# A change to a kernel

A Trainium2 kernel in Tile. Each change is traced through the code before it is run; then its result is given, and at the end why.

## The inputs

From the reference program:

~~~python
D_MODEL = 1024
BATCH = 1
SEQ = 1024
DEPTH = 1
CHUNK = 64
LEFT_CHUNKS = 8
BAND = (LEFT_CHUNKS + 1) * CHUNK
ATT_HEADS = 8
ATT_HEAD_DIM = 64
ATT_WIDTH = ATT_HEADS * ATT_HEAD_DIM
MAX_REL_DIST = 128
SGU_CHUNK = 128
SGU_GROUPS = 4
SGU_WIDTH = 512
SGU_GROUP_DIM = SGU_WIDTH // SGU_GROUPS
N_BRANCHES = 2
IN_WIDTH = 3 * ATT_WIDTH + 2 * SGU_WIDTH + N_BRANCHES * D_MODEL
D_FF = -(-(8 * D_MODEL) // (3 * 256)) * 256
EPS = 1e-6
kernel_name = "hybrid_chunk_attn_sgu_block"
_first_inputs = setup_inputs
_narrow_inputs = setup_inputs
~~~

The reference program's inputs, by name, type and shape:

~~~text
x: float32 [1, 1024, 1024]
norm_mix: float32 [1, 1024]
w_in: float32 [1, 1024, 4608]
att_rel_bias: float32 [1, 8, 257]
sgu_norm_gain: float32 [1, 512]
sgu_norm_bias: float32 [1, 512]
sgu_w: float32 [1, 4, 128, 128]
sgu_b: float32 [1, 4, 128]
w_br_att: float32 [1, 512, 1024]
w_br_sgu: float32 [1, 512, 1024]
b_gate: float32 [1, 2, 1024]
w_out: float32 [1, 1024, 1024]
norm_ffn: float32 [1, 1024]
w_ffn_in: float32 [1, 1024, 5632]
w_ffn_out: float32 [1, 2816, 1024]
norm_final: float32 [1024]
~~~

## The kernel

This version passes the check below.

~~~python
from contextlib import ExitStack
import numpy as np
import concourse.bass as bass
import concourse.tile as tile
from concourse import mybir
from concourse._compat import with_exitstack
from concourse.masks import make_identity
F32 = mybir.dt.float32
F32R = mybir.dt.float32r
AF = mybir.ActivationFunctionType
OP = mybir.AluOpType
P = 128
D = 1024
S = 1024
KB = D // P
HALF = 512
NT = S // P
HEADS = 8
DH = 64
PAIRS = HEADS // 2
BANDT = 5
GROUPS = 4
DFF = 2816
FB = DFF // P
CHUNKS = ((0, 8), (8, 14), (14, 18), (18, 22))
EPS = 1e-6
NEG = -1e30
GELU_A = 0.044715
GELU_C = 0.7978845608028654
@with_exitstack
def encoder_block(ctx: ExitStack, tc: tile.TileContext, xT, w_in, w_v, w_vs, w_att, w_sgu, w_out,
                  w_ffn_in, w_ffn_out, rel, sgu_wT, sgu_rows, sgu_b, vecs, out):
    nc = tc.nc
    PSUM = bass.MemoryType.PSUM
    const = ctx.enter_context(tc.tile_pool(name="const", bufs=1))
    slots = ctx.enter_context(tc.tile_pool(name="slots", bufs=36))
    wpool = ctx.enter_context(tc.tile_pool(name="wpool", bufs=2))
    tmps = ctx.enter_context(tc.tile_pool(name="tmps", bufs=5))
    small = ctx.enter_context(tc.tile_pool(name="small", bufs=4))
    dram = ctx.enter_context(tc.tile_pool(name="dram", bufs=1, space=bass.MemoryType.DRAM))
    mixer = ctx.enter_context(ExitStack())
    more = mixer.enter_context(tc.tile_pool(name="more", bufs=3))
    ps_d = ctx.enter_context(tc.tile_pool(name="ps_d", bufs=3, space=PSUM))
    banks = ctx.enter_context(ExitStack())
    ps_w = banks.enter_context(tc.tile_pool(name="ps_w", bufs=1, space=PSUM))
    ctx.enter_context(tc.manual_schedule())
    def slot(name, shape=(P, S), dt=F32, pool=slots):
        return pool.tile(list(shape), dt, name=name, tag="slot")
    def tmp(name, shape=(P, HALF), dt=F32):
        return tmps.tile(list(shape), dt, name=name, tag="tmp")
    psum = {"wide": ps_w, "dense": [ps_d], "n": 0}
    def dense_ps(name):
        pools = psum["dense"]
        psum["n"] += 1
        return pools[psum["n"] % len(pools)].tile([P, HALF], F32, name=name, tag="dense")
    def wide_ps(name, tag, shape=(P, S)):
        if psum["wide"] is None:
            return dense_ps(name)
        return psum["wide"].tile(list(shape), F32, name=name, tag=tag)
    units = []
    def block(name, src, cols, keep=None):
        units.append(dict(name=name, src=src, cols=cols, keep=keep))
        return units[-1]
    state = {"dma": 0, "split": 0}
    def two_slots(name, pool=slots):
        return [slot(f"{name}_{part}", dt=F32R, pool=pool) for part in ("hi", "lo")]
    def weight_parts(name, pool=wpool):
        return [pool.tile([P, D], F32R, name=f"{name}_{part}", tag=part) for part in ("hi", "lo")]
    def dma_to(n):
        while state["dma"] < min(n, len(units)):
            u = units[state["dma"]]
            u["raw"] = wpool.tile([P, u["cols"]], F32, name=u["name"] + "_raw", tag="raw")
            nc.sync.dma_start(u["raw"], u["src"])
            state["dma"] += 1
    def split_to(n):
        while state["split"] < min(n, len(units)):
            u = units[state["split"]]
            dma_to(state["split"] + 1)
            u["hi"], u["lo"] = (u["keep"] or weight_parts)(u["name"])
            u["hi"], u["lo"] = u["hi"][:, :u["cols"]], u["lo"][:, :u["cols"]]
            nc.scalar.copy(u["hi"], u["raw"])
            nc.gpsimd.tensor_tensor(out=u["lo"], in0=u["raw"], in1=u["hi"].bitcast(F32), op=OP.subtract)
            state["split"] += 1
    def begin(u):
        n = units.index(u)
        split_to(n + 1)
        dma_to(n + 3)
        split_to(n + 2)
    def split(dst, src, lo_engine=None):
        hi, lo = dst
        nc.scalar.copy(hi, src)
        (lo_engine or nc.gpsimd).tensor_tensor(out=lo, in0=src, in1=hi.bitcast(F32), op=OP.subtract)
    def passes(u, k, rhs):
        hi, lo = rhs
        wh, wl = u["hi"][:, k * P:(k + 1) * P], u["lo"][:, k * P:(k + 1) * P]
        return ((wh, hi), (wh, lo), (wl, hi))
    def half_unit(u, rhs, s, ps):
        kc = len(rhs)
        for k in range(kc):
            for i, (w, x) in enumerate(passes(u, k, rhs[k])):
                nc.tensor.matmul(ps, w, x[:, s], start=k == 0 and i == 0, stop=k == kc - 1 and i == 2)
                yield
    pending = []
    def late_ops(keep, n=None):
        while len(pending) > keep and n != 0:
            if next(pending[0], 0) == 0:
                pending.pop(0)
            elif n is not None:
                n -= 1
    def dense(u, rhs, evac):
        begin(u)
        for half in range(2):
            ps = dense_ps(f"{u['name']}_{half}")
            s = slice(half * HALF, (half + 1) * HALF)
            late_ops(1)
            yield from half_unit(u, rhs, s, ps)
            ops = evac(half, s, ps)
            if ops is not None:
                pending.append(ops)
    def drain(*gens):
        for g in gens:
            for _ in g:
                pass
    qw, kw, uw = {}, {}, {}
    for j in range(PAIRS):
        qw[j] = block(f"wq{j}", w_in[j], D)
        kw[j] = block(f"wk{j}", w_in[4 + j], D)
        if j == 0:
            vw = [block(f"wv{i}", w_v[i], D, keep=two_slots) for i in range(4)]
    for g in range(GROUPS):
        uw[g] = block(f"wu{g}", w_in[8 + g], D)
    gw = {}
    bw = {}
    for b, wb in enumerate((w_att, w_sgu)):
        for j in range(KB):
            gw[b, j] = block(f"wg{b}_{j}", w_in[12 + 8 * b + j], D)
            bw[b, j] = block(f"wb{b}_{j}", wb[j], HALF)
            if b == 0 and j == 1:
                vsw = [block(f"wvs{i}", w_vs[i], D, keep=lambda n, i=i: two_slots(n, late if i < 3 else more)) for i in range(4)]
    ow = [[block(f"wo{half}_{j}", w_out[j], D) for j in range(KB)] for half in range(2)]
    vec = const.tile([P, 40], F32, name="vec")
    nc.scalar.dma_start(vec, vecs)
    g_mix, g_ffn, g_fin, b_gate = vec[:, 0:8], vec[:, 8:16], vec[:, 16:24], vec[:, 24:40]
    ident = const.tile([P, P], F32, name="ident")
    make_identity(nc, ident)
    ones = const.tile([P, 1], F32, name="ones")
    nc.gpsimd.memset(ones, 1.0)
    minus_half = const.tile([P, NT], F32, name="minus_half")
    nc.gpsimd.memset(minus_half, -0.5)
    def inverse_rms(name, ss, n):
        a = small.tile([P, n], F32, name=name + "_a", tag="rms_a")
        y = small.tile([P, n], F32, name=name + "_y", tag="rms_y")
        t = small.tile([P, n], F32, name=name + "_t", tag="rms_t")
        nc.vector.tensor_scalar(a, ss, 1.0 / D, EPS, op0=OP.mult, op1=OP.add)
        return newton(y, a, t)
    def newton(y, a, t):
        nc.gpsimd.tensor_tensor(out=y, in0=a, in1=minus_half[:, :a.shape[1]], op=OP.pow)
        nc.vector.scalar_tensor_tensor(t, y, -0.5, y, op0=OP.mult, op1=OP.mult)
        nc.vector.tensor_tensor(out=t, in0=t, in1=a, op=OP.mult)
        nc.vector.scalar_tensor_tensor(y, t, 1.5, y, op0=OP.add, op1=OP.mult)
        return y
    def sum_features(name, acc, n, tag="v"):
        ps = wide_ps(name, tag, (P, HALF if tag == "v" else S))
        for i in range(n):
            nc.tensor.matmul(ps[:, i:i + 1], acc[:, i * P:(i + 1) * P], ones, start=True, stop=True)
        return ps[:, :n]
    def spread(cols, ps, n):
        for i in range(n):
            nc.tensor.transpose(ps[:, i * P:(i + 1) * P], cols[:, i:i + 1].to_broadcast([P, P]), ident)
    xg = []
    acc = slot("acc")
    def load_x(k):
        xk = slot(f"x{k}")
        nc.sync.dma_start(xk, xT[k * P:(k + 1) * P, :])
        hi, lo = slot(f"xh{k}", dt=F32R), slot(f"xl{k}", dt=F32R)
        xg.append((hi, lo))
        nc.scalar.activation(hi, xk, AF.Copy, scale=g_mix[:, k:k + 1])
        return xk
    def square_x(k, xk):
        hi, lo = xg[k]
        nc.vector.scalar_tensor_tensor(lo, xk, g_mix[:, k:k + 1], hi.bitcast(F32), op0=OP.mult, op1=OP.subtract)
        q = acc if k == 0 else slot(f"xq{k}")
        nc.scalar.activation(q, xk, AF.Square)
        if k:
            nc.vector.tensor_tensor(out=acc, in0=acc, in1=q, op=OP.add)
    def load_first(u, c0, c1):
        s = slice(c0, c1)
        if c0 == 0:
            for part in ("raw", "hi", "lo"):
                u[part] = wpool.tile([P, D], F32 if part == "raw" else F32R, name=u["name"] + part, tag=part)
        nc.sync.dma_start(u["raw"][:, s], u["src"][:, s])
        nc.scalar.copy(u["hi"][:, s], u["raw"][:, s])
        nc.gpsimd.tensor_tensor(out=u["lo"][:, s], in0=u["raw"][:, s], in1=u["hi"][:, s].bitcast(F32), op=OP.subtract)
    warm = small.tile([P, 1], F32, name="warm", tag="warm", bufs=1)
    nc.scalar.activation(warm, ones, AF.Square)
    x0 = load_x(0)
    load_first(qw[0], 0, 2 * P)
    load_first(kw[0], 0, 2 * P)
    square_x(0, x0)
    x1 = load_x(1)
    load_first(qw[0], 2 * P, D)
    load_first(kw[0], 2 * P, D)
    square_x(1, x1)
    state["dma"] = state["split"] = 2
    for k in range(2, KB):
        square_x(k, load_x(k))
        if k >= 6:
            split_to(k - 3)
    dma_to(6)
    split_to(6)
    first = [dense_ps("q0a"), dense_ps("q0b"), dense_ps("k0a"), wide_ps("k0b", "v", (P, HALF))]
    for k in range(KB):
        for i, u in enumerate((qw[0], kw[0])):
            for n, (w, x) in enumerate(passes(u, k, xg[k])):
                for half in range(2):
                    nc.tensor.matmul(first[2 * i + half], w, x[:, half * HALF:(half + 1) * HALF],
                                     start=k == 0 and n == 0, stop=k == KB - 1 and n == 2)
    ss = sum_features("ss1", acc, NT, "t")
    def project(ps, pieces, t):
        for k in range(KB):
            u, i = pieces[k // 2], k % 2
            wh, wl = (u[part][:, i * HALF:(i + 1) * HALF] for part in ("hi", "lo"))
            hi, lo = (x[:, t * P:(t + 1) * P] for x in xg[k])
            for n, (a, b) in enumerate(((hi, wh), (hi, wl), (lo, wh))):
                nc.tensor.matmul(ps, a, b, start=k == 0 and n == 0, stop=k == KB - 1 and n == 2)
                yield
    dma_to(6)
    split_to(6)
    v = [(slot(f"vh{i}", (P, 2, HALF), F32R), slot(f"vl{i}", (P, 2, HALF), F32R)) for i in range(NT // 2)]
    rstd = slot("rstd")
    rstd_tok = const.tile([P, NT], F32, name="rstd_tok")
    def head_operands(j):
        return {n: slot(f"{n}{j}", dt=F32R) for n in ("qa", "qb", "ka", "kb", "kl")}
    def q_evac(o):
        def evac(half, s, ps):
            t = tmp("qt")
            nc.vector.scalar_tensor_tensor(t, ps, DH ** -0.5, rstd[:, s], op0=OP.mult, op1=OP.mult)
            yield 1
            nc.scalar.copy(o["qa"][:DH, s], t[:DH])
            yield 1
            nc.scalar.copy(o["qb"][DH:, s], t[DH:])
            yield 1
            nc.gpsimd.tensor_tensor(out=o["qa"][DH:, s], in0=t[:DH], in1=o["qa"][:DH, s].bitcast(F32), op=OP.subtract)
            nc.gpsimd.tensor_tensor(out=o["qb"][:DH, s], in0=t[DH:], in1=o["qb"][DH:, s].bitcast(F32), op=OP.subtract)
        return evac
    def k_evac(o):
        def evac(half, s, ps):
            t = tmp("kt")
            nc.vector.tensor_tensor(out=t, in0=ps, in1=rstd[:, s], op=OP.mult)
            yield 1
            nc.scalar.copy(o["ka"][:DH, s], t[:DH])
            yield 1
            nc.scalar.copy(o["kb"][DH:, s], t[DH:])
            yield 1
            nc.vector.tensor_copy(o["ka"][DH:, s], o["ka"][:DH, s].bitcast(F32))
            yield 1
            nc.vector.tensor_copy(o["kb"][:DH, s], o["kb"][DH:, s].bitcast(F32))
            yield 1
            for n, r in (("ka", slice(0, DH)), ("kb", slice(DH, P))):
                nc.gpsimd.tensor_tensor(out=o["kl"][r, s], in0=t[r], in1=o[n][r, s].bitcast(F32), op=OP.subtract)
        return evac
    nc.vector.tensor_copy(rstd_tok, inverse_rms("rms1", ss, NT))
    qk = {0: head_operands(0)}
    for i in range(NT // 2):
        ps = wide_ps(f"v{i}", "st"[i % 2], (P, 2, HALF))
        for n in range(2):
            drain(project(ps[:, n], vw, 2 * i + n))
            if i == 0 and n == 0:
                ps2 = wide_ps("rstd1", "t")
                spread(rstd_tok, ps2, NT)
                nc.scalar.copy(rstd, ps2)
        if i:
            dma_to(6 + i)
            split_to(5 + i)
        if i == 0:
            for evac, tiles in ((q_evac(qk[0]), first[:2]), (k_evac(qk[0]), first[2:])):
                for half in range(2):
                    drain(evac(half, slice(half * HALF, (half + 1) * HALF), tiles[half]))
        for n in range(2):
            t = 2 * i + n
            hi, lo = (x[:, n] for x in v[i])
            nc.scalar.activation(hi, ps[:, n], AF.Copy, scale=rstd_tok[:, t:t + 1])
            nc.vector.scalar_tensor_tensor(lo, ps[:, n], rstd_tok[:, t:t + 1], hi.bitcast(F32),
                                           op0=OP.mult, op1=OP.subtract)
    att = [slot(f"att{j}", pool=more if j else slots) for j in range(PAIRS)]
    biases = {}
    band = BANDT * P
    def load_bias(h):
        b = apool.tile([P, band], F32, name=f"bias{h}", tag="bias", bufs=4)
        nc.sync.dma_start(b[:, 3 * P:], rel[h])
        nc.gpsimd.tensor_copy(b[:, :3 * P], b[:, 3 * P:3 * P + 1].to_broadcast([P, 3 * P]))
        nc.gpsimd.memset(b[DH:, :64], NEG)
        nc.gpsimd.memset(b[:DH, band - 64:], NEG)
        biases[h] = b
    steps = [(2 * j + n, (t + 4 * n) % NT) for j in range(PAIRS) for t in range(NT) for n in range(2)]
    live = {}
    def scores(i):
        h, t = steps[i]
        nb = min(t + 1, BANDT)
        w = nb * P
        k0 = (t + 1) * P - w
        o = qk[h // 2]
        q, k, r = ((o["qa"], o["ka"], slice(0, DH)), (o["qb"], o["kb"], slice(DH, P)))[h % 2]
        parts = 2 if nb == BANDT else 1
        c = w // parts
        ps = wide_ps(f"s{i}", "s", (P, 2, HALF))
        qs = slice(t * P, (t + 1) * P)
        for a in range(parts):
            ks = slice(k0 + a * c, k0 + (a + 1) * c)
            nc.tensor.matmul(ps[:, a, :c], q[:, qs], k[:, ks], start=True, stop=False)
            nc.tensor.matmul(ps[:, a, :c], q[r, qs], o["kl"][r, ks], start=False, stop=True)
        p = apool.tile([P, band], F32, name=f"p{i}", tag="p")
        low, tot, inv = (small.tile([P, 1], F32, name=f"{n}{i}", tag=n) for n in ("low", "tot", "inv"))
        bias = biases[h][:, band - w:]
        nc.vector.tensor_tensor_reduce(
            out=p[:, :w].rearrange("p (a c) -> p a c", a=parts), in0=ps[:, :parts, :c],
            in1=bias.rearrange("p (a c) -> p a c", a=parts), scale=-1.0, scalar=3e38,
            op0=OP.add, op1=OP.min, accum_out=low)
        live[i] = dict(p=p[:, :w], low=low, tot=tot, inv=inv, nb=nb)
    def exponents(i):
        e = live[i]
        nc.scalar.activation(e["p"], e["p"], AF.Exp, bias=e["low"], scale=-1.0, accum_out=e["tot"])
        nc.vector.reciprocal(e["inv"], e["tot"])
        nc.vector.tensor_scalar(e["p"], e["p"], e["inv"], None, op0=OP.mult)
    def turn(i):
        e = live[i]
        ps = wide_ps(f"t{i}", "t")
        for b in range(e["nb"]):
            nc.tensor.transpose(ps[:, b * P:(b + 1) * P], e["p"][:, b * P:(b + 1) * P], ident)
        w = e["nb"] * P
        hi, lo = (apool.tile([P, band], F32R, name=f"pt{n}{i}", tag=f"pt{n}") for n in "hl")
        nc.scalar.copy(hi[:, :w], ps[:, :w])
        nc.vector.tensor_tensor(out=lo[:, :w], in0=ps[:, :w], in1=hi[:, :w].bitcast(F32), op=OP.subtract)
        e["pt"] = (hi, lo)
    def values(i):
        h, t = steps[i]
        e = live.pop(i)
        hi, lo = e["pt"]
        ps = wide_ps(f"o{i}", "v", (P, HALF))[:DH, :P]
        nb = e["nb"]
        for b in range(nb):
            kt = t - nb + 1 + b
            vh, vl = (x[:, kt % 2, h * DH:(h + 1) * DH] for x in v[kt // 2])
            bs = slice(b * P, (b + 1) * P)
            for n, (x, y) in enumerate(((vh, hi), (vh, lo), (vl, hi))):
                nc.tensor.matmul(ps, x, y[:, bs], start=b == 0 and n == 0, stop=b == nb - 1 and n == 2)
        r = slice((h % 2) * DH, (h % 2) * DH + DH)
        nc.vector.tensor_copy(att[h // 2][r, t * P:(t + 1) * P], ps)
    def project_pair(j):
        qk[j] = head_operands(j)
        yield from dense(qw[j], xg, q_evac(qk[j]))
        yield from dense(kw[j], xg, k_evac(qk[j]))
    def gelu_ops(x):
        a = tmp("gelu")
        def cubic():
            nc.scalar.activation(a, x, AF.Square)
            yield 1
            nc.vector.tensor_scalar(a, a, GELU_A, 1.0, op0=OP.mult, op1=OP.add)
            yield 1
            nc.gpsimd.tensor_tensor(out=a, in0=a, in1=x, op=OP.mult)
            yield 1
        def rest(dst):
            nc.scalar.activation(a, a, AF.Tanh, scale=GELU_C)
            yield 1
            nc.vector.scalar_tensor_tensor(dst, a, 1.0, x, op0=OP.add, op1=OP.mult)
            yield 1
        return cubic, rest
    gu = []
    def project_u(g):
        gu.append(slot(f"gu{g}"))
        def evac(half, s, ps):
            x = tmp("ux")
            nc.vector.tensor_tensor(out=x, in0=ps, in1=rstd[:, s], op=OP.mult)
            yield 1
            cubic, rest = gelu_ops(x)
            yield from cubic()
            yield from rest(gu[g][:, s])
        yield from dense(uw[g], xg, evac)
    def take(gen, n):
        for _ in range(n):
            if next(gen, 0) == 0:
                return
    with tc.tile_pool(name="apool", bufs=2) as apool:
        load_bias(0)
        load_bias(1)
        filler = iter(())
        for i in range(len(steps) + 2):
            if i % (2 * NT) == 0 and i < len(steps):
                drain(filler)
                late_ops(0)
                j = i // (2 * NT) + 1
                filler = project_pair(j) if j < PAIRS else (x for g in range(GROUPS) for x in project_u(g))
            share = 8 if i < 2 or i >= len(steps) else 3 if j < PAIRS else 5
            if i < len(steps):
                if i % NT == 4 and j < PAIRS:
                    load_bias(2 * j + i // NT % 2)
                scores(i)
            take(filler, share)
            late_ops(0, 1)
            if 1 <= i <= len(steps):
                turn(i - 1)
            if i < len(steps):
                exponents(i)
            take(filler, share)
            late_ops(0, 1 if j < PAIRS else 2)
            if i >= 2:
                values(i - 2)
        drain(filler)
        late_ops(0)
    late = mixer.enter_context(tc.tile_pool(name="late", bufs=6))
    vh = []
    rows = slot("rows", (P, 2, HALF))
    nc.sync.dma_start(rows, sgu_rows.partition_broadcast(P))
    mix = slot("mix", (P, 2, GROUPS, P), pool=more)
    nc.sync.dma_start(mix[:, 0], sgu_wT)
    nc.sync.dma_start(mix[:, 1], sgu_b.partition_broadcast(P))
    for g in range(GROUPS):
        nc.gpsimd.affine_select(out=mix[:, 0, g], in_=mix[:, 0, g], pattern=[[1, P]], compare_op=OP.is_ge,
                                fill=0.0, base=0, channel_multiplier=-1)
    def gate_values():
        split_to(units.index(vsw[-1]) + 1)
        vh.extend(slot(f"vs{i}", (P, 2, HALF)) for i in range(NT // 2))
        agg = small.tile([P, NT, 2], F32, name="agg", tag="agg", bufs=1)
        scale = small.tile([P, NT], F32, name="lnr", tag="lnr", bufs=1)
        rest = {}
        def gelu_end(t):
            y = vh[t // 2][:, t % 2]
            drain(rest.pop(t)(y))
            stats = small.tile([P, 6], F32, name=f"stats{t}", tag="stats")
            nc.vector.bn_stats(stats, y)
            nc.vector.bn_aggr(agg[:, t], stats)
        def deviations(t0, n):
            a, s = (small.tile([P, n], F32, name=f"ln{x}{t0}", tag=f"ln{x}") for x in "as")
            r = scale[:, t0:t0 + n]
            nc.vector.tensor_scalar(a, agg[:, t0:t0 + n, 1], 0.25, EPS, op0=OP.mult, op1=OP.add)
            newton(r, a, s)
            nc.vector.tensor_scalar(r, r, 0.5, None, op0=OP.mult)
        def normalize(t):
            y = vh[t // 2][:, t % 2]
            nc.vector.scalar_tensor_tensor(y, y, agg[:, t, 0:1], rows[:, 0], op0=OP.subtract, op1=OP.mult)
            nc.vector.scalar_tensor_tensor(y, y, scale[:, t:t + 1], rows[:, 1], op0=OP.mult, op1=OP.add)
        for t in range(NT):
            ps = dense_ps(f"vs{t}")
            drain(project(ps, vsw, t))
            x = tmp("vsx")
            nc.scalar.activation(x, ps, AF.Copy, scale=rstd_tok[:, t:t + 1])
            cubic, rest[t] = gelu_ops(x)
            drain(cubic())
            if t:
                gelu_end(t - 1)
            if t == 4:
                deviations(0, 4)
            if t > 4:
                normalize(t - 5)
                after = units.index(vsw[-1]) + 1
                dma_to(after + t - 4)
                split_to(after + t - 5)
        normalize(3)
        yield 1
        gelu_end(NT - 1)
        yield 1
        deviations(4, 4)
        yield 1
        for t in range(4, NT):
            normalize(t)
            yield 1
    sgu = []
    def mix_positions(g):
        pair = two_slots(f"sgu{g}", late if g < 3 else more)
        sgu.append(pair)
        mp = wide_ps(f"mix{g}", "st"[g % 2], (P, NT, P))
        for t in range(NT):
            nc.tensor.matmul(mp[:, t], vh[t // 2][:, t % 2, g * P:(g + 1) * P], mix[:, 0, g], start=True, stop=True)
        for half in range(2):
            s = slice(half * HALF, (half + 1) * HALF)
            m = tmp("mixed")
            nc.vector.tensor_tensor(out=m.rearrange("p (n t) -> p n t", n=4), in0=mp[:, 4 * half:4 * half + 4],
                                    in1=mix[:, 1, g][:, None, :].to_broadcast([P, 4, P]), op=OP.add)
            nc.vector.scalar_tensor_tensor(m, m, 0.5, gu[g][:, s], op0=OP.mult, op1=OP.mult)
            split([d[:, s] for d in pair], m)
    attT = []
    for j in range(PAIRS):
        attT.append(two_slots(f"attT{j}"))
        split(attT[j], att[j], nc.vector)
    m0, merged = [], []
    def gate_evac(b, j, gate):
        def evac(half, s, ps):
            gate[half] = tmp("gate")
            nc.vector.tensor_tensor(out=gate[half], in0=ps, in1=rstd[:, s], op=OP.mult)
            nc.scalar.activation(gate[half], gate[half], AF.Sigmoid, bias=b_gate[:, 8 * b + j:8 * b + j + 1])
        return evac
    def branch_evac(b, j, gate):
        def evac(half, s, ps):
            if half == 0:
                m0.append(slot(f"m0_{j}")) if b == 0 else merged.append(two_slots(f"merged{j}"))
            if b == 0:
                nc.vector.tensor_tensor(out=m0[j][:, s], in0=ps, in1=gate[half], op=OP.mult)
                return
            last = j == KB - 1
            if last and half:
                split_to(units.index(ow[0][1]) + 1)
            m = tmp("merged")
            nc.vector.tensor_tensor(out=m, in0=ps, in1=gate[half], op=OP.mult)
            (nc.vector if last else nc.gpsimd).tensor_tensor(out=m, in0=m, in1=m0[j][:, s], op=OP.add)
            split([d[:, s] for d in merged[j]], m, nc.vector)
        return evac
    ending = iter(())
    for b, rhs in enumerate((attT, sgu)):
        for j in range(KB):
            gate = {}
            for n, _ in enumerate(dense(gw[b, j], xg, gate_evac(b, j, gate))):
                if n % 6 == 5:
                    next(ending, 0)
            drain(dense(bw[b, j], rhs, branch_evac(b, j, gate)))
            if b == 0 and j == 1:
                ending = gate_values()
                next(ending)
            if b == 0 and 2 <= j < 2 + GROUPS:
                mix_positions(j - 2)
    mixer.close()
    banks.close()
    ps_f = ctx.enter_context(tc.tile_pool(name="ps_f", bufs=5, space=PSUM))
    psum.update(wide=None, dense=[ps_d] * 3 + [ps_f] * 5, n=-1)
    ffn = ctx.enter_context(ExitStack())
    fpool = ffn.enter_context(tc.tile_pool(name="fpool", bufs=2))
    def ftmp(name):
        return fpool.tile([P, HALF], F32, name=name, tag="ftmp", bufs=6)
    h = []
    h_dram = dram.tile([KB, P, S], F32, name="h_dram")
    act_dram = dram.tile([FB, P, S], F32, name="act_dram")
    halves = (slice(0, HALF), slice(HALF, S))
    def add_squares(acc, x, first, engine):
        if first:
            nc.scalar.activation(acc, x, AF.Square)
            return
        q = tmp("sq")[:, :x.shape[1]]
        nc.scalar.activation(q, x, AF.Square)
        engine.tensor_tensor(out=acc, in0=acc, in1=q, op=OP.add)
    def residual(j):
        if j < KB:
            h.append(slot(f"h{j}"))
            nc.sync.dma_start(h[j], xT[j * P:(j + 1) * P, :])
    def operand(name):
        return [[slot(f"{name}{part}{i}", (P, 2, HALF), F32R) for i in range(2)] for part in "hl"]
    def put(name, k, src, lo_engine):
        split([x[k // 2][:, k % 2] for x in right[name]], src, lo_engine)
    right = {}
    exact = [slot(f"exact{i}", (P, 2, HALF)) for i in range(KB // 2)]
    def normed(k, s, bc, dst):
        nc.vector.scalar_tensor_tensor(dst, h[k][:, s], g_ffn[:, k:k + 1], bc, op0=OP.mult, op1=OP.mult)
    AHEAD = 4
    order = [(p, f) for f in range(AHEAD) for p in "12"]
    for f in range(FB):
        order += [("5", f)] * (f == 0 or f >= AHEAD) + [("6", f), ("3", f), ("7", f)]
        if f + 1 < AHEAD:
            order += [("5", f + 1), ("4", f)]
        elif f + 1 < FB:
            order += [("1", f + 1), ("4", f), ("2", f + 1)]
        else:
            order += [("4", f)]
    moving = {"1": "b11", "2": "b21", "3": "b22", "4": "t4", "5": "t1", "6": "t2", "7": "t3"}
    raws, sums, parts, state_f = {}, {}, {}, {"next": 0}
    def load_pair(f, which=(0, 1)):
        if f < FB:
            if f in raws:
                pass
            elif f in (2, 3):
                raws[f] = [slot(f"f{n}{f}") for n in "gu"]
            else:
                pool = (fpool, wpool)[f % 2]
                raws[f] = [pool.tile([P, D], F32, name=f"f{n}{f}", tag="raw") for n in "gu"]
            for i in which:
                nc.sync.dma_start(raws[f][i], w_ffn_in[i * FB + f])
    def combine(name, op, x, y):
        t = fpool.tile([P, HALF], F32, name=name, tag="sum", bufs=3)
        nc.vector.tensor_tensor(out=t, in0=x, in1=y, op=op)
        return t
    def prepare_to(n):
        while state_f["next"] < min(n, len(order)):
            i = state_f["next"]
            p, f = order[i]
            if i % 2 == 0:
                parts[i // 2] = weight_parts(f"w{i}", (fpool, fpool, wpool, wpool)[i // 2 % 4])
            (g0, g1), (u0, u1) = ((x[:, :HALF], x[:, HALF:]) for x in raws[f])
            if p == "5":
                src = sums["s1"] = combine(f"s1_{f}", OP.add, u0, u1)
            elif p == "6":
                src = sums["s2"] = combine(f"s2_{f}", OP.subtract, sums["s1"], g0)
            elif p == "3":
                src = combine(f"s4_{f}", OP.subtract, g1, sums["s2"])
            elif p == "7":
                src = combine(f"s3_{f}", OP.subtract, g0, u0)
            else:
                src = {"1": g0, "2": g1, "4": u1}[p]
            c = slice(i % 2 * HALF, (i % 2 + 1) * HALF)
            split([x[:, c] for x in parts[i // 2]], src)
            if p == "4":
                load_pair({0: 4, 1: 5}.get(f, f + 2 if f > 3 else FB))
            state_f["next"] += 1
    acc = [ftmp("acc0"), ftmp("acc1")]
    residual(0)
    stream = [(half, j) for half in range(2) for j in range(KB)]
    begin(ow[0][0])
    for n, (half, j) in enumerate(stream):
        s = halves[half]
        if half == 0:
            residual(j + 1)
        ps = dense_ps(f"wo{half}_{j}")
        drain(half_unit(ow[half][j], merged, s, ps))
        if n + 1 < len(stream):
            begin(ow[stream[n + 1][0]][stream[n + 1][1]])
        if n == KB + 4:
            load_pair(0)
        if n == KB + 6:
            load_pair(1)
        if n >= KB + 5:
            prepare_to(n - KB - 4 + (n == KB + 7))
        if n == KB:
            cols = inverse_rms("rms2_0", sum_features("ss2_0", acc[0], 4), 4)
        if n == KB + 1:
            ps2 = dense_ps("bc2_0")
            spread(cols, ps2, 4)
            bc = ftmp("bc")
            nc.scalar.copy(bc, ps2)
        nc.vector.tensor_tensor(out=h[j][:, s], in0=h[j][:, s], in1=ps, op=OP.add)
        add_squares(acc[half], h[j][:, s], j == 0, nc.vector)
        if half == 1:
            nc.sync.dma_start(h_dram[j], h[j])
            for k in ((), (0,), (1, 2), (3, 4), (5, 6), (7,), (), ())[j]:
                if k % 4 == 0:
                    name = ("b11", "b21")[k // 4]
                    right[name] = operand(name)
                blk = exact[k // 2][:, k % 2]
                normed(k, halves[0], bc, blk)
                put(name, k % 4, blk, nc.vector)
    live = {}
    def product(i):
        p, f = order[i]
        e = live.setdefault(f, {})
        name, first = {"1": ("c1", True), "2": ("c1", False), "5": ("c3", True), "3": ("c3", False),
                       "6": ("c2", True), "7": ("c2", False), "4": ("c2", False)}[p]
        if first:
            e[name] = dense_ps(f"{name}_{f}")
        wh, wl = (x[:, i % 2 * HALF:(i % 2 + 1) * HALF] for x in parts[i // 2])
        for k in range(4):
            hi, lo = (x[k // 2][:, k % 2] for x in right[moving[p]])
            ws = slice(k * P, (k + 1) * P)
            for n, (w, x) in enumerate(((wh, hi), (wh, lo), (wl, hi))):
                nc.tensor.matmul(e[name], w[:, ws], x, start=first and k == 0 and n == 0,
                                 stop=k == 3 and n == 2, skip_group_check=True)
        if i % 2:
            del parts[i // 2]
    def store_act(f, half, x):
        nc.sync.dma_start(act_dram[f][:, halves[half]], x)
    def collect(i):
        p, f = order[i]
        e = live[f]
        if p == "1":
            if f < 2:
                e["sg"] = [ftmp(f"p1_{f}"), ftmp(f"g0_{f}")]
            else:
                t = slot(f"sg{f}", (P, 2, HALF))
                e["sg"] = [t[:, 0], t[:, 1]]
            nc.scalar.copy(e["sg"][0], e["c1"])
        elif p == "2":
            nc.scalar.activation(e["sg"][1], e["c1"], AF.Silu)
        elif p == "5":
            e["p15"] = ftmp(f"p15_{f}")
            nc.scalar.copy(e["p15"], e["c3"])
            nc.gpsimd.tensor_tensor(out=e["p15"], in0=e["p15"], in1=e["sg"][0], op=OP.add)
        elif p == "6":
            e["g"] = tmp(f"g{f}")
            nc.vector.tensor_tensor(out=e["g"], in0=e["c2"], in1=e["sg"][0], op=OP.add)
        elif p == "3":
            nc.vector.tensor_tensor(out=e["g"], in0=e["c3"], in1=e["g"], op=OP.add)
            nc.scalar.activation(e["g"], e["g"], AF.Silu)
        elif p == "7":
            u = tmp(f"u1_{f}")
            nc.vector.tensor_tensor(out=u, in0=e["c2"], in1=e["p15"], op=OP.add)
            nc.vector.tensor_tensor(out=u, in0=u, in1=e["g"], op=OP.mult)
            store_act(f, 1, u)
        else:
            u = tmp(f"u0_{f}")
            nc.vector.tensor_tensor(out=u, in0=e["c2"], in1=e["sg"][0], op=OP.add)
            nc.vector.tensor_tensor(out=u, in0=u, in1=e["sg"][1], op=OP.mult)
            store_act(f, 0, u)
            del live[f]
    b12, t12, b22 = [], [], []
    def at(tiles, k):
        return tiles[k // 2][:, k % 2]
    def fill(tiles, name):
        tiles.extend(slot(f"{name}{i}", (P, 2, HALF)) for i in range(2))
    def other_operands(bc):
        fill(b12, "b12")
        fill(t12, "t12")
        right["t1"] = operand("t1")
        for k in range(4):
            normed(k, halves[1], bc, at(b12, k))
            nc.vector.tensor_tensor(out=at(t12, k), in0=at(b12, k), in1=at(exact, k), op=OP.subtract)
            put("t1", k, at(t12, k), nc.vector if k % 2 else nc.gpsimd)
            yield 1
        fill(b22, "b22f")
        right["t2"] = operand("t2")
        for k in range(4):
            normed(4 + k, halves[1], bc, at(b22, k))
            nc.vector.tensor_tensor(out=at(t12, k), in0=at(b22, k), in1=at(t12, k), op=OP.subtract)
            put("t2", k, at(t12, k), nc.vector if k % 2 else nc.gpsimd)
            yield 1
        right["b22"] = operand("b22")
        for k in range(4):
            put("b22", k, at(b22, k), nc.vector if k % 2 else nc.gpsimd)
            yield 1
        for k in range(4):
            nc.vector.tensor_tensor(out=at(b12, k), in0=at(b22, k), in1=at(b12, k), op=OP.subtract)
            nc.vector.tensor_tensor(out=at(exact, 4 + k), in0=at(exact, 4 + k), in1=at(t12, k), op=OP.subtract)
            if k % 2:
                yield 1
        for name, tiles in (("t3", b12), ("t4", exact[2:])):
            right[name] = operand(name)
            for k in range(4):
                put(name, k, at(tiles, k), nc.vector if k % 2 else nc.gpsimd)
                yield 1
    others = iter(())
    last_pair = order.index(("4", FB - 2))
    for i in range(last_pair + 1):
        prepare_to(i + 4)
        product(i)
        collect(i)
        if i == 0:
            for n in range(2):
                load_pair(2, (n,))
                load_pair(3, (n,))
            cols = inverse_rms("rms2_1", sum_features("ss2_1", acc[1], 4), 4)
        if i == 1:
            bc = dense_ps("bc2_1")
            spread(cols, bc, 4)
            others = other_operands(bc)
        take(others, (0, 1, 1, 2, 2, 3, 3, 3, 3, 3, 3)[i] if i < 11 else 2)
    last = len(CHUNKS) - 1
    def hi_lo_slot(name):
        t = slot(name, (P, 2, HALF), F32R)
        return t[:, 0], t[:, 1]
    fo = {}
    for c, (c0, c1) in enumerate(CHUNKS):
        for j in range(KB):
            fo[c, j] = block(f"fo{c}_{j}", w_ffn_out[j][:, c0 * P:c1 * P], (c1 - c0) * P,
                             keep=hi_lo_slot if c == last else None)
    act = {}
    staged = {}
    def stage_act(f):
        staged[f] = slot(f"stage{f}")
        nc.sync.dma_start(staged[f], act_dram[f])
    def split_act(f):
        act[f] = two_slots(f"act{f}")
        split(act[f], staged.pop(f), nc.vector if f % 2 else nc.gpsimd)
    for f in range(3):
        stage_act(f)
    plan = [((0,), (3,)), ((1, 2), (4, 5)), ((3, 4), (6, 7)), ((5, 6), ()), ((7,), ()), ((), ())]
    for i, (ready, coming) in zip(range(last_pair + 1, len(order)), plan):
        prepare_to(i + 5)
        product(i)
        collect(i)
        for n in range(2):
            if n < len(ready):
                split_act(ready[n])
            if n < len(coming):
                stage_act(coming[n])
        if order[i][0] == "3":
            split_to(units.index(fo[0, 0]) + 1)
    h = []
    def reload(j):
        if j < KB:
            h.append(slot(f"h_{j}"))
            nc.sync.dma_start(h[j], h_dram[j])
    reload(0)
    for c, (c0, c1) in enumerate(CHUNKS[:-1]):
        c2, c3 = CHUNKS[c + 1]
        for j in range(KB):
            if c == 0:
                reload(j + 1)
            if c2 + j - 1 in staged:
                split_act(c2 + j - 1)
            if c2 + j < c3:
                stage_act(c2 + j)
            def evac(half, s, ps):
                nc.vector.tensor_tensor(out=h[j][:, s], in0=h[j][:, s], in1=ps, op=OP.add)
            drain(dense(fo[c, j], [act[f] for f in range(c0, c1)], evac))
        for f in range(c0, c1):
            del act[f]
    c = last
    rhs = [act[f] for f in range(*CHUNKS[c])]
    acc = slot("acc3")
    begin(fo[c, 0])
    token_parts = ((0, 512), (512, 768), (768, 1024))
    squares = {}
    def finish(i):
        a, b = token_parts[i]
        s = slice(a, b)
        n = (b - a) // P
        ps = wide_ps(f"ss3_{i}", "v")
        for t in range(n):
            ts = slice(t * P, (t + 1) * P)
            nc.tensor.matmul(ps[:, t:t + 1], acc[:, s][:, ts], ones, start=True, stop=False)
            nc.tensor.matmul(ps[:, t:t + 1], squares[i][:, ts], ones, start=False, stop=True)
        cols = inverse_rms(f"rms3_{i}", ps[:, :n], n)
        yield 1
        ps = dense_ps(f"bc3_{i}")[:, :b - a]
        spread(cols, ps, n)
        rstd = tmp(f"rstd3_{i}")[:, :b - a]
        nc.scalar.copy(rstd, ps)
        yield 1
        for j in range(KB):
            pool = j % 3 == 2
            (nc.gpsimd if pool else nc.vector).tensor_tensor(
                out=y[:, j, s], in0=y[:, j, s], in1=rstd if pool else ps, op=OP.mult)
            if j in (2, 5, 7):
                j0 = {2: 0, 5: 3, 7: 6}[j]
                rows = out[j0 * P:(j + 1) * P, s]
                nc.sync.dma_start(rows.rearrange("(k p) t -> p k t", p=P), y[:, j0:j + 1, s])
            yield 1
    ffn.close()
    ypool = ctx.enter_context(tc.tile_pool(name="ypool", bufs=1))
    y = ypool.tile([P, KB, S], F32, name="y", tag="y")
    end = iter(())
    for i, (a, b) in enumerate(token_parts):
        s = slice(a, b)
        for j in range(KB):
            ps = dense_ps(f"last{i}_{j}")[:, :b - a]
            drain(half_unit(fo[c, j], rhs, s, ps))
            if i == 0 and j + 1 < KB:
                begin(fo[c, j + 1])
            nc.vector.tensor_tensor(out=h[j][:, s], in0=h[j][:, s], in1=ps, op=OP.add)
            if 1 < j:
                nc.vector.tensor_tensor(out=acc[:, s], in0=acc[:, s], in1=squares[i], op=OP.add)
            squares[i] = tmp(f"sq3_{i}_{j}")[:, :b - a] if j else acc[:, s]
            nc.scalar.activation(squares[i], h[j][:, s], AF.Square)
            nc.scalar.activation(y[:, j, s], h[j][:, s], AF.Copy, scale=g_fin[:, j:j + 1])
            if i:
                take(end, {2: 1, 4: 2, 5: 2, 6: 2}.get(j, 0))
        drain(end)
        end = finish(i)
    drain(end)
def _blocks(w):
    k, n = w.shape[0] // P, w.shape[1] // P
    return np.ascontiguousarray(w.reshape(k, P, n, P).transpose(2, 1, 0, 3).reshape(n, P, k * P))
def _pieces(w):
    return np.ascontiguousarray(w.reshape(4, 2, P, HALF).transpose(0, 2, 1, 3).reshape(4, P, 2 * HALF))
def kernel(**inputs):
    import concourse.bacc as _bacc
    from concourse.bass_utils import run_bass_kernel_spmd as _run
    a = {n: np.asarray(v) for n, v in inputs.items()}
    w_in = a["w_in"][0]
    far = np.clip(P + np.arange(P)[:, None] - np.arange(2 * P)[None, :], -P, P) + P
    arrays = {
        "xT": a["x"][0].T,
        "w_in": _blocks(np.concatenate([w_in[:, :1024], w_in[:, 1536:2048], w_in[:, 2560:]], axis=1)),
        "w_v": _pieces(w_in[:, 1024:1536]),
        "w_vs": _pieces(w_in[:, 2048:2560]),
        "w_att": _blocks(a["w_br_att"][0]),
        "w_sgu": _blocks(a["w_br_sgu"][0]),
        "w_out": _blocks(a["w_out"][0]),
        "w_ffn_in": _blocks(a["w_ffn_in"][0]),
        "w_ffn_out": _blocks(a["w_ffn_out"][0]),
        "rel": a["att_rel_bias"][0][:, far],
        "sgu_wT": a["sgu_w"][0].transpose(2, 0, 1),
        "sgu_rows": np.concatenate([a["sgu_norm_gain"], a["sgu_norm_bias"]], axis=0),
        "sgu_b": a["sgu_b"][0],
        "vecs": np.concatenate([a["norm_mix"][0].reshape(KB, P).T, a["norm_ffn"][0].reshape(KB, P).T,
                                a["norm_final"].reshape(KB, P).T, a["b_gate"][0].reshape(2 * KB, P).T], axis=1),
    }
    arrays = {f"in_{n}": np.ascontiguousarray(v) for n, v in arrays.items()}
    nc = _bacc.Bacc("TRN2", target_bir_lowering=False, num_devices=1, dynamic_dma_scratch_size=1024)
    aps = {n[3:]: nc.dram_tensor(n, v.shape, mybir.dt.from_np(v.dtype), kind="ExternalInput").ap()
           for n, v in arrays.items()}
    out = nc.dram_tensor("out", (D, S), F32, kind="ExternalOutput").ap()
    with tile.TileContext(nc) as tc:
        encoder_block(tc, out=out, **aps)
    r = _run(nc, [arrays], core_ids=[0])
    return np.ascontiguousarray(np.asarray(r.results[0]["out"]).T)[None]
~~~

## The check

Each version is built for the chip and then run in the instruction-level simulator with its race detector on. The run must end, and the outputs must be finite and agree with the reference within bounds. A version can fail by a data race, a semaphore race, a deadlock, NaN or inf, wrong values, a read of memory that it has not written, or a refusal by the build. The simulator fills memory that was never written with NaN and refuses most reads of bytes that still belong to an earlier tile. Tile gives a tile its slot at its first write; tiles of one tag take their slots in the order in which the code first writes them, while other ready work may be reordered; a deadlock over slots is found when the kernel is built. The race detector takes semaphore waits and drains, with what follows from them, as order. Queue order serves between TensorE's matmuls and transposes, except in the row-tile case below; on another engine it does not order a compute instruction's write after an earlier compute instruction's read, whatever the distance. It also counts as data races, when nothing orders them, two engines on one PSUM bank and 32-partition quadrant, reads included; two matmuls from different row tiles of one tiling mode into one bank and quadrant; and two Pool instructions in which different Q7 cores both read or both write the same 16 partitions, the cores being counted from each operand's start partition. A wait on an engine's compute instruction covers its earlier compute instructions. Most reads of SBUF or PSUM bytes last written under another tensor's name are refused, padding included.

## Change 1, to the kernel above

~~~diff
--- before.py
+++ after.py
@@ -548,7 +548,7 @@
     exact = [slot(f"exact{i}", (P, 2, HALF)) for i in range(KB // 2)]
     def normed(k, s, bc, dst):
         nc.vector.scalar_tensor_tensor(dst, h[k][:, s], g_ffn[:, k:k + 1], bc, op0=OP.mult, op1=OP.mult)
-    AHEAD = 4
+    AHEAD = 5
     order = [(p, f) for f in range(AHEAD) for p in "12"]
     for f in range(FB):
         order += [("5", f)] * (f == 0 or f >= AHEAD) + [("6", f), ("3", f), ("7", f)]
@@ -564,7 +564,7 @@
         if f < FB:
             if f in raws:
                 pass
-            elif f in (2, 3):
+            elif f in (2, 3, 4):
                 raws[f] = [slot(f"f{n}{f}") for n in "gu"]
             else:
                 pool = (fpool, wpool)[f % 2]
@@ -595,7 +595,7 @@
             c = slice(i % 2 * HALF, (i % 2 + 1) * HALF)
             split([x[:, c] for x in parts[i // 2]], src)
             if p == "4":
-                load_pair({0: 4, 1: 5}.get(f, f + 2 if f > 3 else FB))
+                load_pair({0: 6, 1: 5}.get(f, f + 2 if f > 4 else FB))
             state_f["next"] += 1
     acc = [ftmp("acc0"), ftmp("acc1")]
     residual(0)
@@ -617,6 +617,8 @@
             prepare_to(n - KB - 4 + (n == KB + 7))
         if n == KB:
             cols = inverse_rms("rms2_0", sum_features("ss2_0", acc[0], 4), 4)
+        if n == 2:
+            nc.scalar.activation(warm, ones, AF.Silu)
         if n == KB + 1:
             ps2 = dense_ps("bc2_0")
             spread(cols, ps2, 4)
@@ -731,6 +733,8 @@
                 load_pair(2, (n,))
                 load_pair(3, (n,))
             cols = inverse_rms("rms2_1", sum_features("ss2_1", acc[1], 4), 4)
+        if i == 2:
+            load_pair(4)
         if i == 1:
             bc = dense_ps("bc2_1")
             spread(cols, bc, 4)
~~~

### Trace

1. The hunks in order.
   - `AHEAD` goes 4 to 5, so `order` starts with ten "1"/"2" products instead of eight.
   - `load_pair`: the raw weights of f=4 move from `fpool` tag `raw` to two tiles of tag `slot` (pool `slots`, bufs=36).
   - `prepare_to`: ("4",0) now loads pair 6, ("4",1) pair 5, and only f>4 loads f+2.
   - `if n == 2`: an extra Silu into `warm` on ScalarE.
   - `if i == 2: load_pair(4)` is new.

2. New order: indices 0-9 are ("1",0),("2",0)...("1",4),("2",4); then 10 ("5",0), 11 ("6",0), 12 ("3",0), 13 ("7",0), 14 ("5",1), 15 ("4",0), 16 ("6",1), 20 ("4",1), 25 ("4",2). For f=1..4 the "5" comes from the `f + 1 < AHEAD` arm, and from f=5 the first term gives it. Each product appears once, 154 in all. After ("4",20) six entries remain, as `plan` has. This closes.

3. Is raws[4] there when read? `prepare_to(i + 4)` first reaches index 8, ("1",4), at i=5. `load_pair(4)` runs at i=2. Closed.

4. Raw ring: f=0 and f=6 use `fpool`, f=1 and f=5 `wpool`, two bufs each. Pair 6 is requested after the last split of pair 0 (`p == "4"`), pair 5 after pair 1's. From f=5 the chain is 7, 8, 9 and so on. No pair is missing; closed.

5. `warm`: the Silu reads `ones` (memset early) and rewrites a [P,1] tile already written on ScalarE; nobody reads it. It keeps its own tag with bufs=1. Closed.

6. Does the tag `slot` still fit in 36? Growth is fg4, fu4 (`fu4` until ("4",4) is split) and sg4, since `collect` takes `slot(f"sg{f}")` for f>=2. By hand, with slots taken at first write:
   - After the w_out stream: h 8, exact 4, b11 4, b21 4 = 20; the 16 merged slots are released by its last matmuls.
   - i=0: f2 and f3 raws, 24.
   - i=1, others step 1: b12_0, t12_0, t1 h0/l0, 28; h0 ends, 27.
   - i=2: f4 raws, 29; step 2 ends h1 and exact0, 27.
   - i=3, steps 3-4: +4 = 31; h2, h3, exact1 end, 28.
   - i=4: sg2, 29; steps 5-6: b22f_0, t2 h0/l0, 32; h4, h5 end, 30.
   - i=5: steps 7-8: +3, h6 and h7 end, 31; step 9: b22 h0/l0, 33.
   - i=6: sg3, 34; step 11: b22 h1/l1, 36. Exactly full, no wait needed yet.
   - i=7: the subtract loop ends b22f and t12, 32; step 15: t3 h0/l0, 34.
   - i=8: sg4, 35; step 16 ends b12_0, 34; step 17: t3 h1/l1, 36; step 18 ends b12_1, 35.

7. i=9, steps 19-21, `right["t4"]`. Cross-check of the 35: six operands (b11, b21, t1, t2, b22, t3) at 4 = 24; exact2 and exact3 = 2; raws f2, f3, f4 = 6; sg2, sg3, sg4 = 3. Total 35. `put("t4", 0, ...)` writes t4h0 by `nc.scalar.copy` (36), then t4l0 by `tensor_tensor` on GpSimd: a 37th. The old code, without f4's two and sg4, stood at 32 here and peaked later at 35 in this step, which agrees with its passing.

8. Can any of the 36 be freed without t4l0?
   - exact2 ends only after k=0 and k=1 are split into t4, lo included; exact3 after k=2, 3.
   - The six operands are read by products up to f=21.
   - sg2 ends at `collect` of ("4",2), index 25, whose product reads t4 itself (`moving["4"] = "t4"`). sg3 and sg4 end later still.
   - Raws f2 end with the split of ("4",2), pair 12 of `parts`. Its pool is `(fpool, fpool, wpool, wpool)[0]`, two bufs, fed by pairs 0,1,4,5,8,9,12. Pair 12 needs pair 8 (products 16, 17) gone. Those follow product 15, ("4",0), on TensorE, and product 15 reads t4. The Trainium skill states that matmuls start and complete in program order.

   So t4l0 waits for a slot whose every release waits for t4l0. The cycle does not depend on timing, and `tc.manual_schedule()` with the first writes of one tag in code order leaves no way around it.

9. Remaining: the `ftmp` users among the `sg` tiles (p1_0, g0_0, p1_1, g0_1) keep f<2, so that ring gains nothing from them. PSUM: c1 of f=4 is evacuated by `collect(8)` and `collect(9)` like its predecessors; the eight dense banks rotate. No other fault appears.

10. Weighing: the slot cycle at the fourth operand's first lo block is certain and is met while the kernel is built. No data is reached with wrong values or a race before that. The forecast is a deadlock over the 36 slots.

Verdict before the run: it deadlocks (chance of passing: 3 in 100).

### Result

The version deadlocked.

~~~text
DeadlockException: Deadlock detected!
Tile fg6_6638 (needed by I-6640, InstDMACopy from kernel.py::573) is waiting for a slot of tag 'raw' of pool 'fpool' (bufs=2); all of that tag's slots are held by fg0_6171, fu0_6172.
Tile t4l0_6585 (needed by I-6588, InstTensorTensor from kernel.py::92) is waiting for a slot of tag 'slot' of pool 'slots' (bufs=36); all of that tag's slots are held by b11h0_6045, b11h1_6046, b11l0_6047, b11l1_6048, b21h0_6133, b21h1_6134, b21l0_6135, b21l1_6136, b22h0_6477, b22h1_6478, b22l0_6479, b22l1_6480, exact2_5654, exact3_5655, fg2_6315, fg3_6318, fg4_6388, fu2_6316, fu3_6319, fu4_6389, sg2_6436, sg3_6498, sg4_6556, t1h0_6362, t1h1_6363, t1l0_6364, t1l1_6365, t2h0_6440, t2h1_6441, t2l0_6442, t2l1_6443, t3h0_6533, t3h1_6534, t3l0_6535, t3l1_6536, t4h0_6583.
If the tiles on a line above must be live at the same time, raise bufs= for their tag or give some of them another tag.
  line 880, in kernel: with tile.TileContext(nc) as tc:
~~~

## Trying a fix

Steps 6 to 8 of the trace found this fault: `t4l0` is the 37th tile in the 36 slots of tag `slot`, and the holders named match the count of step 7. The `fg6` line is the DMA behind it: `fg0` and `fu0` wait for splits queued behind the stuck one.

~~~diff
--- before.py
+++ after.py
@@ -596,4 +596,6 @@
             split([x[:, c] for x in parts[i // 2]], src)
             if p == "4":
+                if f in (0, 2):
+                    load_pair({0: 3, 2: 4}[f], (1,))
                 load_pair({0: 6, 1: 5}.get(f, f + 2 if f > 4 else FB))
             state_f["next"] += 1
@@ -730,10 +732,9 @@
         collect(i)
         if i == 0:
-            for n in range(2):
-                load_pair(2, (n,))
-                load_pair(3, (n,))
+            for f, n in ((2, 0), (3, 0), (2, 1)):
+                load_pair(f, (n,))
             cols = inverse_rms("rms2_1", sum_features("ss2_1", acc[1], 4), 4)
         if i == 2:
-            load_pair(4)
+            load_pair(4, (0,))
         if i == 1:
             bc = dense_ps("bc2_1")
~~~

`fu3` and `fu4` are first read for products 24 and 29, so they load at the splits of ("4", 0) and ("4", 2). The base before `t4` falls from 35 to 33; `t4` then reaches 35, 34, 36 and ends at 35. `fu3` makes 36; `fg2` and `fu2` end before `fu4`. Five pairs stay ahead and no space is added. The risk is the absence of any spare slot, or a miscounted lifetime. Chance of passing: 87 in 100.

The patched version passed the check.

The run confirms that five pairs of "1" and "2" products stay ahead within 36 slots; it does not print the totals, and the patched version was not run on a chip. The patch cures the fault and gives up the early loads of `fu3` and `fu4` and, by count, the one spare slot of the `t4` step. The Silu hunk passed in company. "wait for splits" is false for `fg0`: its last read is the VectorE subtract in `combine` for ("7", 0).

## Why change 1 failed

The rule is in the message: a tile waits while all slots of its tag are held, and with first writes in code order a release that needs the waiting tile never comes. Before the change the slots held 32 tiles before the first write of `t4` and 35 at the peak of the t4 step, because f=4 had its raws in `fpool` and its sg tile came only after ("4",0). One slot of margin was all that protected these lines.

On a chip. The build stops while the instructions are being ordered, so no program exists and nothing reaches a chip.

The trace in hindsight. The forecast was right, by the right cause. Steps 6 to 8 decided it, and the counts of steps 6 and 7 hold. Step 8 is false where it ends both raws of f=2 with the split of ("4",2): that holds for `fu2`, but `fg2` is last read by the VectorE subtract in `combine` for ("7",2), index 23. That read is not behind pair 12; it comes after the VectorE write into `t4l0` for k=1 in the code. The message shows the same for `fg0`, which is still held although its last read takes nothing from `t4`. The conclusion of step 8 stands. For `fu2` its slot chain recounts: ("4",2) is index 25, pair 12 of `parts`, in `fpool` behind pair 8. Step 4 closed the raw ring on its own terms; the message lists `fg6` waiting there too, which the trace did not mention. The patched version keeps the Silu into `warm`, so step 5's closing of that hunk met no objection in the simulator. The totals for the code before the change and for the patched version are by count, not printed by any run.

To carry over. When a change deepens a software pipeline by one stage, add up, at each first write, the live tiles of the tag that the extra stage's inputs and results share, and, where the total exceeds the slots, check that a slot can be freed by work that neither needs the tile being written nor is queued behind its write.
